# A change to a kernel

A Trainium2 kernel in raw Bass. Each change is traced through the code before it is run; then its result is given, and at the end why.

## The inputs

From the reference program:

~~~python
D_MODEL = 2048
BATCH = 1
SEQ = 256
DEPTH = 1
ROPE_THETA = 500000.0
NORM_EPS = 1e-6
BLOCK = 128
MAX_POS_OFFSET = 1024
MLA_HEADS = D_MODEL // 128
MLA_NOPE = 128
MLA_ROPE = 64
MLA_V = 128
MLA_QK = MLA_NOPE + MLA_ROPE
MLA_KV_RANK = D_MODEL // 4
MLA_WIDTH = MLA_HEADS * MLA_V
DIL_GROUPS = ((128, 1), (512, 4), (2048, 16))
DIL_N_GROUPS = 3
DIL_HEADS = D_MODEL // 256
DIL_HEAD_DIM = 128
DIL_ROT = DIL_HEAD_DIM // 4
DIL_WIDTH = DIL_HEADS * DIL_HEAD_DIM
DIL_QKV = 3 * DIL_N_GROUPS * DIL_WIDTH
IN_SIZES = (MLA_HEADS * MLA_QK, MLA_KV_RANK + MLA_ROPE, MLA_WIDTH, DIL_QKV, DIL_WIDTH, D_MODEL, D_MODEL)
IN_SPLITS = (3072, 3648, 5696, 14912, 15936, 17984)
IN_TOTAL = 20032
DEPTH_2 = 2
N_A_LAYERS = DEPTH_2 // 2
N_B_LAYERS = DEPTH_2 - N_A_LAYERS
HEAD_DIM = 128
N_HEADS = D_MODEL // HEAD_DIM
N_KV_A = 4
GROUP_A = N_HEADS // N_KV_A
IDX_HEADS = 16
IDX_DIM = 64
INDEX_TOPK = 256
PLE_DIM = 256
ROPE_THETA_2 = 10000.0
A_BLOCK = 64
B_BLOCK = 128
LN_EPS = 1e-5
def setup_inputs(seed=0):
    out = dict(first_inputs(seed))
    for name, value in second_inputs(seed + 1).items():
        if name != "x":
            out[name + "_2"] = value
    return out
def setup_inputs(seed=0):
    import zlib
    import numpy as np
    out = dict(_drawn_inputs(seed))
    spreads = {}
    factors = {'g_pre': 4.191, 'g_post': 5.315, 'g_kv': 8.0}
    for name, (base, spread) in spreads.items():
        noise = np.random.default_rng([zlib.crc32(name.encode()), seed]).standard_normal(out[name].shape)
        drawn = base * np.exp(spread * noise) if base else spread * noise
        out[name] = __import__('jax').numpy.asarray(drawn.astype(out[name].dtype))
    for name, factor in factors.items():
        out[name] = (out[name] * factor).astype(out[name].dtype)
    return out
~~~

## The kernel

This version passes the check below. Parts that the changes do not touch are left out, as marked.

~~~python
from contextlib import ExitStack
from collections import deque
import numpy as np
import concourse.bass as bass
from concourse import mybir
F32 = mybir.dt.float32
F32R = mybir.dt.float32r
I32 = mybir.dt.int32
ALU = mybir.AluOpType
ACT = mybir.ActivationFunctionType
AX = mybir.AxisListType.X
T = 256
# ... lines 13 to 53 left out
PARTIAL = (9, 2, 3, 4, 5, GATE0, 6, 7, 8)
# ... lines 55 to 146 left out
A0, A1, A2, A3 = 4, 5, 6, 7
# ... lines 148 to 211 left out
KIND = job_kinds()
# ... lines 213 to 271 left out
    runs, slots = {}, []
    def run(name, cols=512, operand="X", k0=0, k1=KT):
        runs[name] = (cols, operand, k0, k1)
# ... lines 275 to 351 left out
class Order:
    def __init__(self):
        self.plan = weight_plan()
        self.runs, self.slots = product_runs()
# ... lines 356 to 360 left out
        self.at = {x: s for s, x in enumerate(self.slots)}
# ... lines 362 to 374 left out
        self.home, self.before, self.nth = [], [], []
# ... lines 376 to 390 left out
        self.pair, turn, sums = {}, 0, 0
# ... lines 392 to 425 left out
    def counts(self):
        nth = {b: 1 for b in (3, A0, A1, A2, A3)}
        count = {"side": 4, "half": 0}
        self.fill, self.after, self.use, self.half = {}, {}, {}, {}
        self.nat, self.nat_before, self.seen_nat = {}, {}, []
        for kind, a, b in self.walk:
            if kind == "slot":
# ... lines 433 to 438 left out
                if self.slots[a][1] + 2 == self.runs[name][3]:
                    count["half"] += 1
                    self.half[name] = count["half"]
# ... lines 442 to 454 left out
def first_and_second_block(nc, i, out):
    o = Order()
    plan, slots, runs = o.plan, o.slots, o.runs
    fill, after, at, use = o.fill, o.after, o.at, o.use
    ctx = ExitStack()
    place = [0]
    for _, _, _, cols, _ in plan:
        place.append(place[-1] + 256 * cols)
    def sem(name):
        return ctx.enter_context(nc.semaphore(name))
    def sb(name, where, shape, dt=F32):
        return nc.alloc_sbuf_tensor_at(name, shape, dt, offset=where)
    P = [ctx.enter_context(nc.psum_tensor(f"G{n}", [128, 512], F32)) for n in range(4)]
    P += [ctx.enter_context(nc.psum_tensor(f"A{n}", [128, 512], F32)) for n in range(4)]
# ... lines 469 to 471 left out
    XH = sb("XH", 53376, [128, KT, T], F32R)
    XL = sb("XL", 69760, [128, KT, T], F32R)
    FT = sb("FT", 86144, [128, KT, T])
# ... lines 475 to 481 left out
    dil = sb("dil", 120448, [128, 9216])
# ... lines 483 to 488 left out
    sqx = dil[:, 0:4096].rearrange("p (k t) -> p k t", k=KT)
    spare = {n: dil[:, x:x + 1024].rearrange("p (h n) -> p h n", h=2) for n, x in zip(SPARED, (1024, 7744, 2048))}
    cs = dil[:, 4096:6144]
    rst = dil[:, 6656:6912]
    ang = dil[:, 6912:7200].rearrange("p (h f) -> p h f", h=2)
    turns = dil[:, 7200:7488].rearrange("p (h f) -> p h f", h=2)
    inv = dil[:, 7488:7632]
    cols_ = dil[:, 7632:7680]
    mods = dil[:, 7712:7744]
    crow = kept[0:1, 2:4].rearrange("p a h n -> p (a h n)")
    csil = small[:, 0:16]
    BH = sb("BH", 157312, [128, 8, T], F32R)
    BL = sb("BL", 165504, [128, 8, T], F32R)
    dqT = dil[:, 0:3072].rearrange("p (g h t) -> p g h t", g=3, h=4)
    dkT = dil[:, 3072:6144].rearrange("p (g h t) -> p g h t", g=3, h=4)
    dV = dil[:, 6144:9216].rearrange("p (g q n) -> p g q n", g=3, q=2)
    mqT = sb("mqT", 173696, [128, 6, T])
    mkT = sb("mkT", 179840, [128, 4, T])
# ... lines 507 to 510 left out
    rb = [sb(f"rb{n}", 197248 + 512 * n, [128, 128]) for n in range(2)]
    S1 = sb("S_", 198272, [128, 1536])
    PT1 = sb("PT_", 204416, [128, 1536])
    st1 = sb("st_", 210560, [128, 32])
# ... lines 515 to 520 stand in the diff
    Xn = sb("Xn", 173696, [128, 2, D])
    GG = sb("GG", 190080, [128, D])
    pT = sb("pT", 198272, [128, 4, T])
    accg = sb("accg", 202368, [128, D])
# ... lines 525 to 528 left out
    CP = sb("CP", 210560, [128, 3072])
    st2 = sb("st2", 222848, [128, 96])
    pen = sb("pen", 223232, [128, 384])
    kTa = dil[:, 0:1024].rearrange("p (h t) -> p h t", h=4)
    Va = dil[:, 1024:2048].rearrange("p (q n) -> p q n", q=2)
    qTa = dil[:, 2048:3072].rearrange("p (h t) -> p h t", h=4)
    Gd = [dil[:, 3072 + 1024 * n:4096 + 1024 * n].rearrange("p (q n) -> p q n", q=2) for n in range(2)]
    S2 = dil[:, 5120:6656]
    E2 = dil[:, 6656:8192]
    C2 = CP[:, 0:1536]
    PT2 = CP[:, 1536:3072]
    LB = CP[:, 0:D]
# ... lines 541 to 547 stand in the diff
    strict = masks[:, 1, :]
    ln_stats = small[:, 0:48].rearrange("p (h c s) -> p h c s", h=2, c=4)
    ln_mean = small[:, 48:52].rearrange("p (h s) -> p h s", h=2)
    raw_landed = [sem(f"raw_landed{n}") for n in range(NRAW + NADA + OPENING)]
    c_landed, cols_landed, inv_landed, pos_landed = sem("c_landed"), sem("cols_landed"), sem("inv_landed"), sem("pos_landed")
    x_landed = [sem(f"x_landed{n}") for n in range(4)]
    csil_landed, ident_landed, mask_landed = sem("csil_landed"), sem("ident_landed"), sem("mask_landed")
    gk_landed, gp_landed, gb_landed, x2_landed, pT_landed = (sem(f"{n}_landed") for n in ("gk", "gp", "gb", "x2", "pT"))
    strict_landed, lg_landed, lb_landed, pl_landed = (sem(f"{n}_landed") for n in ("strict", "lg", "lb", "pl"))
    spilled = {(layer, c): sem(f"spilled{layer}{c}") for layer in range(2) for c in range(4)}
    out_landed = [sem(f"out_landed{n}") for n in range(4)]
    slot_done, half_done, side_full, squares_summed = (sem(n) for n in ("slot_done", "half_done", "side_full", "squares_summed"))
    moved = [sem(f"moved_G{n}") for n in range(4)] + [sem(f"moved_A{n}") for n in range(4)]
    hi_done, lo_done, modulated, gated = (sem(n) for n in ("hi_done", "lo_done", "modulated", "gated"))
    x_hi, x_lo, side_hi, rows_made, rows_gp = (sem(n) for n in ("x_hi", "x_lo", "side_hi", "rows_made", "rows_gp"))
# ... lines 563 to 569 stand in the diff
    row_squared, rms_sum, rms_root, ln_var, ln_root, ln_ready, row_scaled, gained = (
        sem(n) for n in ("row_squared", "rms_sum", "rms_root", "ln_var", "ln_root", "ln_ready", "row_scaled", "gained"))
    log_made, decayed, ranked, penned = (sem(n) for n in ("log_made", "decayed", "ranked", "penned"))
    ple_added, vector_step, scalar_step = sem("ple_added"), sem("vector_step"), sem("scalar_step")
    def operand(name):
        return {"X": (XH, XL), "C": (CH, CL), "B": (BH, BL), "P": (None, None)}[runs[name][1]]
    def whole_operand(name):
        return pT[:, 2 * int(name[2]):2 * int(name[2]) + 2, :] if name[:2] == "pe" else FT
    def heads4(b, hf):
        return b[:, hf, :].rearrange("p (h d) -> p h d", h=4)
    def score_place(qb, h):
        if qb == 0:
            return A0, h * 128, h * 128
        return (A1, A3)[h // 2], (h % 2) * 256, 512 + h * 256
    def head_tiles(S):
        return [S[:, score_place(qb, h)[2] + 128 * kb:score_place(qb, h)[2] + 128 * kb + 128]
                for qb in range(2) for h in range(4) for kb in range(qb + 1)]
    def transposed(job):
        if job[0] == "d":
            return (dqT, dkT)[job[2] == "k"][:, int(job[3])].rearrange("p h t -> p (h t)")
        if job[0] == "m":
            p = int(job[3])
            return (mqT[:, 3 * p:3 * p + 3, :] if job[2] == "q" else mkT[:, 2 * p:2 * p + 2, :]).rearrange("p h t -> p (h t)")
        if job[0:2] == "qi":
            c = int(job[2])
            return qiT[:, 3 * c:3 * c + (3, 3, 2)[c], :].rearrange("p h t -> p (h t)")
        return (qTa if job[1] == "q" else kTa)[:, :, :].rearrange("p h t -> p (h t)")
    def rope_parts(job):
        kind = KIND[job]
        if job == "kpe":
            return [(kpe[:, hf, 0:64].rearrange("p (h d) -> p h d", h=1), 0,
                     kpe[:, hf, 128:192].rearrange("p (h d) -> p h d", h=1), 1, R_MLA) for hf in range(2)]
# ... lines 602 to 614 left out
    def rope_views(job, hf):
        src, off, dst, heads, (f0, r) = rope_parts(job)[hf]
        late = KIND[job] == "qi" or job == "key" or job[0] in "ka"
        late = late and job != "kpe"
        width = 2 * r * heads
        x = src[:, :, off:off + 2 * r].rearrange("p h (s r) -> p h s r", s=2)
        ta = (rc if late else ra)[hf][:, 0:width].rearrange("p (h s r) -> p h s r", h=heads, s=2)
        tb = (rd if late else rb)[hf][:, 0:width].rearrange("p (h s r) -> p h s r", h=heads, s=2)
        c = cosT[:, hf, f0:f0 + r][:, None, None, :].to_broadcast([128, heads, 2, r])
        s = sinT[:, hf, f0:f0 + r][:, None, :].to_broadcast([128, heads, r])
        return x, ta, tb, c, s, dst.rearrange("p h (s r) -> p h s r", s=2)
    def shift_no(k):
        return next(o.ordinal[n] for n in range(len(plan)) if plan[n][0] == "ada"
# ... lines 628 to 633 stand in the diff
        return at[({"r1": "gd3", "r2": "aq3", "r3": "pg03", "r4": "bv3"}[job], 2 * j)]
    def last_slot(name):
        return at[(name, runs[name][3] - 2)]
    def ple_rows(job):
        return last_slot({"mx": "om3", "nx0": "oo3", "nx1": "oa3", "nx2": "ob3"}["mx" if job[:2] == "mx" else job])
    def mask_of(kind, qb, nk):
        return masks[:, kind, 128 * qb:128 * qb + nk]
# ... lines 641 to 647 left out
    def tensor_program():
        pe = nc.tensor
        def first_rows():
            pe.wait_ge(c_landed, 16)
            pe.wait_ge(ones_set, 1)
            for n in range(4):
                pe.matmul(P[A0 + n][:, :], ones[0:1, :], crow[:, 512 * n:512 * n + 512],
                          start=True, stop=True).then_inc(side_full, 1)
        def open_products():
            for kk in range(2):
                pe.wait_ge(h_ready, kk + 1)
                for x, n in enumerate(STARTED[:OPENING]):
# ... lines 660 to 673 left out
        def operand_ready(name, k):
# ... lines 675 to 680 left out
            elif name == "od0":
                for h in (k, k + 1):
                    bank, nth, _ = fill[(f"dil{h // 4}", 6 * (h % 4) + 5)][0]
# ... lines 684 to 699 left out
        def slot(s):
# ... lines 701 to 717 left out
            for kk, hf in ((0, 0), (1, 0), (0, 1), (1, 1)) if ends else ((0, 0), (0, 1), (1, 0), (1, 1)):
                k = k0 + kk
                acc = P[use[name][hf][0]][:, 0:cols]
                half = slice(hf * 128, (hf + 1) * 128)
                w = slice(kk * cols, (kk + 1) * cols)
                if s in o.whole:
                    ins = pe.matmul(acc, whole_operand(name)[:, k, half], raw[o.home[n]][:, w],
                                    start=(k == start), stop=(k == end - 1))
                else:
                    wh, wl = whi[o.rank[s] % NSPL][:, w], wlo[o.rank[s] % NSPL][:, w]
                    pe.matmul(acc, xh[:, k, half], wh, start=(k == start), stop=False)
                    pe.matmul(acc, xh[:, k, half], wl, start=False, stop=False)
                    ins = pe.matmul(acc, xl[:, k, half], wh, start=False, stop=(k == end - 1))
# ... lines 731 to 733 left out
        def transposes(f, srcs):
            bank, nth, _ = f
            pe.wait_ge(moved[bank], nth - 1)
            for n, a in enumerate(srcs):
                ins = pe.transpose(P[bank][0:a.shape[1], 128 * n:128 * n + 128], a, ident[:, :])
            ins.then_inc(side_full, 1)
        def rows_to_heads(job, step):
            kind, b = KIND[job], nat[o.nat[job]]
# ... lines 742 to 754 left out
            for n, f in enumerate(fill[(job, step)]):
                transposes(f, srcs[4 * n:4 * n + 4])
        def scores_wait(job):
            kind = KIND[job]
            if kind == "dil":
                jobs = [f"d{job[3]}{x}{g}" for g in range(3) for x in "qk"]
            elif job[0] == "m":
                jobs = [f"m{job[3]}{x}{p}" for x in "qk" for p in range(2)]
            elif kind == "att":
                jobs = ["ka", f"aq{job[3]}"] if job == "att0" else [f"aq{job[3]}"]
            else:
                jobs = [f"bq{job[2]}", f"bk{job[2]}"]
            for x in jobs:
                for bank, nth, _ in fill[(x, 0 if KIND[x] in ("copy", "mk") else 1)]:
                    pe.wait_ge(moved[bank], nth)
            if job == "mla0":
                bank, nth, _ = fill[("kpe", 2)][0]
                pe.wait_ge(moved[bank], nth)
        def scores(job, pairs):
            scores_wait(job)
            for bank, nth, _ in fill[(job, 0)]:
                pe.wait_ge(moved[bank], nth - 1)
            for qb in range(2):
                for h in range(4):
                    bank, x, _ = score_place(qb, h)
                    nk = 128 * (qb + 1)
                    ps = pairs(h, slice(qb * 128, qb * 128 + 128), nk)
                    for n, (l, r) in enumerate(ps):
# ... lines 783 to 788 stand in the diff
            for n, f in enumerate(fill[(job, step)]):
                transposes(f, tiles[4 * n:4 * n + 4])
        def weighted_values(job, step, PT, v):
            for bank, nth, _ in fill[(job, step - 1)]:
                pe.wait_ge(moved[bank], nth)
            for bank, nth, _ in fill[(job, step)]:
                pe.wait_ge(moved[bank], nth - 1)
            n = 0
            for qb in range(2):
                for h in range(4):
                    for kb in range(qb + 1):
                        ins = pe.matmul(P[A0 + qb][:, h * 128:(h + 1) * 128], PT[:, n * 128:(n + 1) * 128], v(h, kb),
                                        start=(kb == 0), stop=(kb == qb))
                        n += 1
                ins.then_inc(side_full, 1)
        def heads_turned(job, step, S, pv):
            rows = S[:, 0:1024].rearrange("p (q n) -> p q n", q=2)
            for bank, nth, _ in fill[(job, pv)]:
                pe.wait_ge(moved[bank], nth)
            for p, f in enumerate(fill[(job, step)]):
                transposes(f, [rows[:, qb, h * 128:(h + 1) * 128] for h in (2 * p, 2 * p + 1) for qb in range(2)])
# ... lines 810 to 817 stand in the diff
                weights_turned(job, step, S, 3)
            elif step == 5 and job[0] == "m":
                pe.wait_ge(mv_copied, after[(f"m{n}k1", 0, "mv_copied")])
                weighted_values(job, step, PT, lambda h, kb: mV[:, kb, h * 128:(h + 1) * 128])
            elif step == 5:
# ... lines 823 to 825 left out
                weighted_values(job, step, PT, lambda h, kb: Va[:, kb, n * 128:(n + 1) * 128])
            elif step == 7:
                heads_turned(job, step, S, 5)
        def stick(job, step):
            if step == 0:
                scores(job, lambda h, q, nk: [(qTa[:, h, q], kTa[:, h, 0:nk])])
            elif step == 8:
                weights_turned(job, step, S2, 7)
            elif step == 9:
                for bank, nth in use[f"bv{job[2]}"]:
                    pe.wait_ge(moved[bank], nth)
                weighted_values(job, step, PT2, lambda h, kb: Va[:, kb, h * 128:(h + 1) * 128])
            elif step == 11:
                heads_turned(job, step, S2, 9)
        def dilated(job, step):
            h, x = step // 6, step % 6
            f = fill[(job, step)]
            if x == 0:
                if h == 0:
                    scores_wait(job)
                for bank, nth, _ in f:
                    pe.wait_ge(moved[bank], nth - 1)
                for qb, g in [(a, b) for a in range(2) for b in range(3)]:
                    nk = 128 * (qb + 1)
                    bank, c = (A0, g * 128) if qb == 0 else ((A1, g * 256) if g < 2 else (A3, 0))
                    ins = pe.matmul(P[bank][:, c:c + nk], dqT[:, g, h, qb * 128:(qb + 1) * 128],
                                    dkT[:, g, h, 0:nk], start=True, stop=True)
                    if (qb, g) in ((0, 2), (1, 1), (1, 2)):
                        ins.then_inc(side_full, 1)
            elif x == 3:
                weights_turned(job, step, S1, step - 1)
            elif x == 4:
# ... lines 858 to 865 left out
                for n in range(9):
                    qb, g, kb = (0, n, 0) if n < 3 else (1, (n - 3) // 2, (n - 3) % 2)
                    ins = pe.matmul(P[A0][:, qb * 128:qb * 128 + 128], PT1[:, n * 128:(n + 1) * 128],
                                    dV[:, g, kb, h * 128:(h + 1) * 128], start=(n in (0, 3)), stop=(n in (2, 8)))
                ins.then_inc(side_full, 1)
# ... lines 871 to 874 left out
        def new_rows(job, step):
# ... lines 876 to 878 left out
            else:
                src, k = Xn, 2 * step
                part_job, c = f"np{job[2]}", step // 2
                pe.wait_ge(rows_made, after[(part_job, c, "rows_made")] + 4)
                if c and part_job != "np0":
# ... lines 884 to 902 stand in the diff
                if step == 1:
                    rows_to_heads(job, step)
            elif kind in ("copy", "mk"):
# ... lines 906 to 910 left out
            elif kind == "dil":
# ... lines 912 to 914 left out
            elif kind == "lat" and step == 2:
                b = nat[o.nat["kv0"]]
                pe.wait_ge(lat_normed, 1)
                for n, f in enumerate(fill[(job, step)]):
                    transposes(f, [b[:, hf, (2 * n + j) * 128:(2 * n + j + 1) * 128] for j in range(2) for hf in range(2)])
            elif kind == "kpe" and step == 2:
                pe.wait_ge(doubled, 1)
                transposes(fill[(job, step)][0], [kpe[:, hf, 128:256] for hf in range(2)])
# ... lines 923 to 925 left out
            elif kind == "topk" and fill[(job, step)]:
                index_scores(step)
            elif kind == "gg":
# ... lines 929 to 932 left out
                pe.matmul(P[bank][:, :], ones[:, :], accg[:, 512 * step:512 * step + 512],
                          start=True, stop=True).then_inc(side_full, 1)
            elif kind == "xr":
# ... lines 936 to 938 left out
                for n, f in enumerate(fill[(job, step)]):
# ... lines 940 to 943 left out
        for n in range(2):
            pe.wait_ge(sq_added, n + 1)
            for k in range(4):
                ins = pe.matmul(P[3][:, 0:T], ones[:, :], sqx[:, 8 * n + k, :], start=(n + k == 0), stop=(n + k == 4))
        ins.then_inc(squares_summed, 1)
        for _ in range(12):
            pe.matmul(P[2][:, 0:T], ones[:, :], sqx[:, 0, :], start=True, stop=True)
# ... lines 951 to 956 left out
    def scalar_program():
# ... lines 958 to 963 left out
        def squares(n):
            ac.wait_ge(x_landed[n], 16)
            s4 = slice(4 * n, 4 * n + 4)
            ac.activation(sqx[:, s4, :], FT[:, s4, :], ACT.Square).then_inc(squared, 1)
        def silu_of_c(n):
            ac.wait_ge(side_full, n + 1)
            ac.activation(cs[:, 512 * n:512 * n + 512], P[A0 + n][:, :], ACT.Silu).then_inc(moved[A0 + n], 1)
# ... lines 971 to 986 left out
        def product_done(name, hf):
            if hf == 0:
                ac.wait_ge(half_done, o.half[name])
            else:
                ac.wait_ge(slot_done, last_slot(name) + 1)
        def nat_room(name):
# ... lines 993 to 998 left out
            elif prev == "kv0":
                ac.wait_ge(side_full, fill[("lat", 2)][1][2])
            elif prev == "qi2":
                ac.wait_ge(side_full, fill[("key", 2)][0][2])
            elif kind == "mk":
                ac.wait_ge(side_full, fill[(prev, 0)][0][2])
                ac.wait_ge(mv_copied, after[(prev, 0, "mv_copied")])
            else:
                ac.wait_ge(side_full, fill[(prev, 0 if kind == "copy" else 1)][1][2])
# ... lines 1008 to 1031 left out
        def move_rows(name, dst, func=ACT.Copy):
            cols = runs[name][0]
            for hf in range(2):
                product_done(name, hf)
                bank = use[name][hf][0]
                ac.activation(dst[:, hf, 0:cols], P[bank][:, 0:cols], func).then_inc(moved[bank], 1)
        def move(name):
# ... lines 1039 to 1045 left out
            elif name == "kv1":
                b = nat[o.nat["kv0"]]
                for hf in range(2):
# ... lines 1049 to 1051 left out
                    ac.activation(kpe[:, hf, 0:64], P[bank][:, 224:288], ACT.Copy).then_inc(moved[bank], 1)
# ... lines 1053 to 1083 left out
        def move_part(name):
# ... lines 1085 to 1087 left out
            for hf in range(2):
                product_done(name, hf)
                bank = use[name][hf][0]
                dst = part[PARTIAL.index(n)][:, hf, :] if g == 0 else spare[n][:, hf, :]
                if g == 0 and hf == 0 and n in STARTED[-OPENING:]:
                    ac.wait_ge(slot_done, OPENING)
                ac.activation(dst, P[bank][:, :], ACT.Copy).then_inc(moved[bank], 1)
        def turned_rows(job, step, dst):
            bank, nth, no = fill[(job, step)][0]
            n = min(512, dst.shape[1])
            ac.wait_ge(side_full, no)
            ac.activation(dst[:, 0:n], P[bank][:, 0:n], ACT.Copy).then_inc(moved[bank], 1)
        def weights_moved(job, step, PT):
            for n in (0, 2):
                bank, nth, no = fill[(job, step)][n]
                w = min(512, PT.shape[1] - 512 * n) if KIND[job] != "dil" or n == 0 else 128
                ac.wait_ge(side_full, no)
                ac.activation(PT[:, 512 * n:512 * n + w], P[bank][:, 0:w], ACT.Copy).then_inc(moved[bank], 1)
        def heads_moved(job, step, tile0):
            bank, nth, no = fill[(job, step)][0]
            ac.wait_ge(side_full, no)
            ac.activation(FT[:, tile0:tile0 + 2, :], P[bank][:, :].rearrange("p (h n) -> p h n", h=2),
                          ACT.Copy).then_inc(moved[bank], 1)
        def exponentials(job, step):
            n, S, PT, st, scale = att_kind(job)
            qb = step - 2
            nk = 128 * (qb + 1)
            ac.wait_ge(negmaxed, after[(job, 1, "negmaxed")] - 1 + qb)
            for h in range(4):
                so = score_place(qb, h)[2]
                x = 4 * qb + h
                ins = ac.activation(S[:, so:so + nk], S[:, so:so + nk], ACT.Exp, bias=st[:, 8 + x:9 + x], scale=scale,
                                    accum_out=st[:, 16 + x:17 + x])
            ins.then_inc(exped, 1)
        def dilated(job, step):
            h, x = step // 6, step % 6
# ... lines 1124 to 1131 left out
            elif x == 5:
                bank, nth, no = fill[(job, step)][0]
                k = 4 * int(job[3]) + h
                ac.wait_ge(side_full, no)
                ac.activation(BH[:, k, :], P[bank][:, 0:256], ACT.Copy).then_inc(side_hi, 1)
        def stick(job, step):
            blocks = [slice(512 * m, 512 * m + 512) for m in range(3)]
            if step == 1:
                for m, sl in enumerate(blocks):
                    ac.wait_ge(moved[fill[(job, 0)][m][0]], fill[(job, 0)][m][1])
                    stick_step[m] = own(ac.activation(E2[:, sl], S2[:, sl], ACT.Abs))
            elif step == 2:
                for m, sl in enumerate(blocks):
                    ac.wait_ge(scalar_step, stick_step[m])
                    stick_step[m] = own(ac.activation(E2[:, sl], E2[:, sl], ACT.Exp, scale=-1.0))
            elif step == 3:
                for m, sl in enumerate(blocks):
# ... lines 1149 to 1157 left out
        def new_tiles(job, step):
            k = 4 * int(job[2]) + 2 * step if job[:2] == "mx" else 2 * step
            bank, nth, no = fill[(job, step)][0]
            ac.wait_ge(side_full, no)
# ... lines 1162 to 1173 left out
        def latent(step):
# ... lines 1175 to 1182 left out
            elif step == 2:
                for n, (bank, nth, no) in enumerate(fill[("lat", 2)]):
                    ac.wait_ge(side_full, no)
# ... lines 1186 to 1202 left out
        def piece(job, step):
# ... lines 1204 to 1213 left out
            elif kind == "att":
                n, S, PT, _, _ = att_kind(job)
# ... lines 1216 to 1234 left out
            elif kind == "silu":
                dst, name = (dG, "d0z") if job == "sd" else (mG[0], "m0z")
# ... lines 1237 to 1248 left out
            elif kind == "topk" and fill[(job, step)]:
                bank, nth, no = fill[(job, step)][0]
                ac.wait_ge(side_full, no)
# ... lines 1252 to 1289 left out
    def vector_program():
        ve = nc.vector
# ... lines 1292 to 1296 left out
        def take(n):
# ... lines 1298 to 1305 left out
            if kind == "ada":
                f = c0 // 128
                if o.ordinal[n] == 1:
                    ve.wait_ge(cols_landed, 16)
                    ve.wait_ge(moved[A3], 1)
# ... lines 1311 to 1318 left out
            dst = accg[:, c0 - 4096:c0 - 4096 + 512]
# ... lines 1320 to 1342 left out
        def norm_rows(k, n):
            ve.tensor_tensor(FT[:, k:k + n, :], FT[:, k:k + n, :],
                             rst[:, None, :].to_broadcast([128, n, T]), ALU.mult).then_inc(normed, 1)
# ... lines 1346 to 1349 left out
        def product_done(name, hf):
            if hf == 0:
                ve.wait_ge(half_done, o.half[name])
            else:
                ve.wait_ge(slot_done, last_slot(name) + 1)
        def nat_room(name):
            prev = o.nat_before[name]
            if prev == "kv0":
                ve.wait_ge(side_full, fill[("lat", 2)][1][2])
            elif prev is not None:
                ve.wait_ge(side_full, fill[(prev, 1)][1][2])
# ... lines 1361 to 1385 left out
        def move(name):
# ... lines 1387 to 1402 left out
            elif name[:2] == "om":
                c = int(name[2])
                for hf in range(2):
                    dst = GL[0][:, hf, 512 * c:512 * c + 512]
# ... lines 1407 to 1410 left out
                    ve.tensor_tensor(dst, P[bank][:, :], dst, ALU.mult).then_inc(moved[bank], 1)
# ... lines 1412 to 1426 left out
            elif name[:2] == "oo":
                c = int(name[2])
                s = slice(512 * c, 512 * c + 512)
# ... lines 1430 to 1474 left out
        def turned_rows(job, step, dst):
            bank, nth, no = fill[(job, step)][1]
            w = dst.shape[1] - 512
            ve.wait_ge(side_full, no)
            ve.tensor_copy(dst[:, 512:512 + w], P[bank][:, 0:w]).then_inc(moved[bank], 1)
        def weights_moved(job, step, PT):
            bank, nth, no = fill[(job, step)][1]
            ve.wait_ge(side_full, no)
            ve.tensor_copy(PT[:, 512:1024], P[bank][:, :]).then_inc(moved[bank], 1)
        def heads_moved(job, step, tile0):
            bank, nth, no = fill[(job, step)][1]
            ve.wait_ge(side_full, no)
            ve.tensor_copy(FT[:, tile0 + 2:tile0 + 4, :],
                           P[bank][:, :].rearrange("p (h n) -> p h n", h=2)).then_inc(moved[bank], 1)
        def attention(job, step):
            n, S, PT, st, scale = att_kind(job)
            if step == 1:
                if job == "att0":
                    ve.wait_ge(penned, 2)
                for qb in range(2):
                    nk = 128 * (qb + 1)
                    for h in range(4):
                        bank, x, so = score_place(qb, h)
                        f = fill[(job, 0)][0 if qb == 0 else 1 + h // 2]
                        if qb == 0 and h == 0 or qb == 1 and h in (0, 2):
                            ve.wait_ge(side_full, f[2])
                        mask = mask_of(0, qb, nk) if job[0] == "m" else pen[:, 128 * qb:128 * qb + nk]
                        ins = ve.tensor_tensor_reduce(S[:, so:so + nk], P[bank][:, x:x + nk], mask, 1.0, -3e38,
                                                      ALU.add, ALU.max, st[:, 4 * qb + h:4 * qb + h + 1])
                        if qb == 0 and h == 3 or qb == 1 and h in (1, 3):
                            ins.then_inc(moved[bank], 1)
                    ve.wait_ge(moved[f[0]], f[1])
                    ve.tensor_scalar(st[:, 8 + 4 * qb:12 + 4 * qb], st[:, 4 * qb:4 * qb + 4], -scale, None,
                                     ALU.mult).then_inc(negmaxed, 1)
            elif step == 3:
                ve.wait_ge(exped, after[(job, 3, "exped")])
# ... lines 1511 to 1513 left out
            elif step == 6:
                rows = S[:, 0:1024].rearrange("p (q n) -> p q n", q=2)
# ... lines 1516 to 1521 left out
                for qb in range(2):
                    bank, nth, no = fill[(job, 5)][qb]
                    ve.wait_ge(side_full, no)
# ... lines 1525 to 1532 left out
        def dilated(job, step):
            h, x = step // 6, step % 6
            u = int(job[3])
            if x == 1:
                if u == 0 and h == 0:
                    ve.wait_ge(mask_landed, 16)
                for f, so, w, g0, ng, m0 in zip(fill[(job, step - 1)], (0, 384, 896), (128, 256, 256), (1, 1, 3),
                                                (3, 2, 1), (0, 128, 128)):
                    ve.wait_ge(side_full, f[2])
                    ve.tensor_tensor(S1[:, so:so + ng * w].rearrange("p (g n) -> p g n", g=ng),
# ... lines 1543 to 1554 left out
            elif x == 4:
# ... lines 1556 to 1562 left out
                ve.wait_ge(side_full, no)
# ... lines 1564 to 1573 left out
        def stick(job, step):
            c = int(job[2])
            if step == 1:
                if c == 0:
                    ve.wait_ge(strict_landed, 16)
                for f, so, nh, nk, m0 in zip(fill[(job, 0)], (0, 512, 1024), (4, 2, 2), (128, 256, 256), (0, 128, 128)):
                    ve.wait_ge(side_full, f[2])
                    ve.scalar_tensor_tensor(
                        out=S2[:, so:so + 512].rearrange("p (h n) -> p h n", h=nh),
                        in0=P[f[0]][:, :].rearrange("p (h n) -> p h n", h=nh), scalar=128 ** -0.5,
                        in1=strict[:, m0:m0 + nk][:, None, :].to_broadcast([128, nh, nk]),
                        op0=ALU.mult, op1=ALU.add).then_inc(moved[f[0]], 1)
            elif step in (4, 5, 6):
                m = step - 4
                sl = slice(512 * m, 512 * m + 512)
# ... lines 1589 to 1593 left out
                for so in range(512 * m, 512 * m + 512, w):
                    back = E2[:, so:so + w][:, ::-1]
                    t = own(ve.tensor_tensor_scan(C2[:, so:so + w][:, ::-1], back, back, 0.0, ALU.add, ALU.max))
                ve.wait_ge(vector_step, t)
                ins = ve.tensor_tensor(S2[:, sl], S2[:, sl], C2[:, sl], ALU.subtract)
# ... lines 1599 to 1602 left out
            elif step == 10:
# ... lines 1604 to 1606 left out
                for qb in range(2):
                    bank, nth, no = fill[(job, 9)][qb]
                    ve.wait_ge(side_full, no)
                    ve.tensor_tensor(rows[:, qb, :], P[bank][:, :], Gd[c % 2][:, qb, :], ALU.mult).then_inc(moved[bank], 1)
            elif step == 11:
                heads_moved(job, step, 4 * c)
        def index_rows(step):
            qb = 0 if step < 8 else 1
# ... lines 1615 to 1626 stand in the diff
                    else:
                        ve.wait_ge(*sum_at)
                        ins = ve.scalar_tensor_tensor(out=w, in0=src, scalar=wi[:, qb, h:h + 1], in1=w,
                                                      op0=ALU.mult, op1=ALU.add)
                    if x < 512 // nk - 1:
                        sum_at[:] = vector_step, own(ins)
                    else:
                        ins.then_inc(ranked, 1)
                        sum_at[:] = ranked, after[("topk", step, "ranked")]
                return
            if step in (4, 16):
                ve.wait_ge(*sum_at)
                sum_at[:] = vector_step, own(ve.tensor_tensor(w, w, mask_of(0, qb, nk), ALU.add))
# ... lines 1640 to 1644 left out
            if step in (7, 19):
                p = pen[:, 128 * qb:128 * qb + nk]
# ... lines 1647 to 1649 left out
                ve.tensor_tensor(p, p, mask_of(0, qb, nk), ALU.add).then_inc(penned, 1)
# ... lines 1651 to 1656 left out
        def latent(step):
# ... lines 1658 to 1670 left out
            else:
                for n, (bank, nth, no) in enumerate(fill[("lat", 2)]):
# ... lines 1673 to 1675 left out
        def doubled_rows(job, step):
            b = kpe if job == "kpe" else nat[o.nat["qi2"]]
            x = 128 if job == "kpe" else 384
# ... lines 1679 to 1685 left out
            elif step == 1:
                ve.wait_ge(roped, after[(job, 0, "roped")])
                for hf in range(2):
                    ins = ve.tensor_copy(b[:, hf, x + 64:x + 128], b[:, hf, x:x + 64])
# ... lines 1690 to 1704 stand in the diff
            if step == 1:
                ve.wait_ge(pos_landed, 64)
                ve.wait_ge(inv_landed, 16)
# ... lines 1708 to 1726 left out
        def gate_rows(c):
            s = slice(512 * c, 512 * c + 512)
            bank, nth, no = fill[("gg", c)][0]
            ve.wait_ge(side_full, no)
# ... lines 1731 to 1746 left out
        def centred(c, hf):
            s = slice(512 * c, 512 * c + 512)
# ... lines 1749 to 1766 left out
        def new_rows(job, c):
            s = slice(512 * c, 512 * c + 512)
# ... lines 1769 to 1833 left out
        ve.tensor_scalar(rst, P[3][:, 0:T], 1.0 / D, EPS, ALU.mult, ALU.add).then_inc(moved[3], 1)
# ... lines 1835 to 1851 left out
    def gpsimd_program():
        gp = nc.gpsimd
# ... lines 1854 to 1871 left out
        def piece(job, step):
            kind = KIND[job]
            if kind in ("qk", "mq", "qi", "kpe", "key"):
                if step == 0:
                    rope(job)
            elif kind == "mk":
# ... lines 1878 to 1881 left out
                if m:
                    gp.wait_ge(side_full, fill[(f"mla{m - 1}", 5)][1][2])
# ... lines 1884 to 1889 left out
            elif kind == "p1":
# ... lines 1891 to 1894 left out
                gp.memset(kz[:, :, :], 0.0).then_inc(kz_set, 1)
# ... lines 1896 to 1903 left out
                gp.dma_start(pT[:, :, :], i["pT"]).then_inc(pT_landed, 16)
            elif kind == "p3":
                gp.wait_ge(rows_made, 8)
# ... lines 1907 to 1913 stand in the diff
                gp.dma_start(LB, i["ln_b_2"][step:step + 1, :].to_broadcast([128, D])).then_inc(lb_landed, 16)
            elif kind == "np" and job != "np0" and step:
                layer = int(job[2]) - 1
                s = slice(512 * step, 512 * step + 512)
# ... lines 1918 to 1935 left out
        gp.memset(ones[:, :], 1.0).then_inc(ones_set, 1)
# ... lines 1937 to 1977 left out
def kernel(**inputs):
# ... lines 1979 to 1984 left out
    given["xT"] = np.ascontiguousarray(np.asarray(inputs["x"])[0].reshape(T, KT, 128).transpose(2, 1, 0))
# ... lines 1986 to 2001 left out
~~~

## The check

Each version is built for the chip and then run in the instruction-level simulator with its race detector on. The run must end, and the outputs must be finite and agree with the reference within bounds. A version can fail by a data race, a semaphore race, a deadlock, NaN or inf, wrong values, a read of memory that it has not written, or a refusal by the build. The simulator fills memory that was never written with NaN and refuses most reads of bytes that still belong to an earlier tile.

## Change 1, to the kernel above

~~~diff
--- before.py
+++ after.py
@@ -515,6 +515,7 @@
     CH = sb("CH", 210688, [128, 4, T], F32R)
     CL = sb("CL", 214784, [128, 4, T], F32R)
     kz = sb("kz", 218880, [128, 2, T])
+    kr2 = sb("kr2", 220928, [128, T])[:, :]
     gk = PT1[:, 0:512]
     kpe = S1[:, 1024:1536].rearrange("p (h n) -> p h n", h=2)
     GL = [dil[:, 4096 * n:4096 * n + 4096].rearrange("p (q n) -> p q n", q=2) for n in range(2)]
@@ -541,7 +542,7 @@
     PL = CP[:, D:3072].rearrange("p (q n) -> p q n", q=2)
     LG = GG
     score_sum = C2[:, 0:512].rearrange("p (q t) -> p q t", q=2)
-    kzi = C2[:, 512:1024].rearrange("p (q t) -> p q t", q=2)
+    ki2 = C2[:, 512:768]
     qiT = FT[:, 8:16, :]
     wi = st2[:, 32:64].rearrange("p (h n) -> p h n", h=2)
     m8 = st2[:, 64:80].rearrange("p (h n) -> p h n", h=2)
@@ -563,7 +564,7 @@
     squared, sq_added, rst_root, normed, h_ready = (
         sem(n) for n in ("squared", "sq_added", "rst_root", "normed", "h_ready"))
     csil_done, ang_done, ang_abs, ang_cos, tables = (sem(n) for n in ("csil_done", "ang_done", "ang_abs", "ang_cos", "tables"))
-    ones_set, kz_set, kzi_set = sem("ones_set"), sem("kz_set"), sem("kzi_set")
+    ones_set, kz_set = sem("ones_set"), sem("kz_set")
     cos_done, roped, doubled, negmaxed, exped, silued, mv_copied = (
         sem(n) for n in ("cos_done", "roped", "doubled", "negmaxed", "exped", "silued", "mv_copied"))
     lat_squared, lat_sum, lat_root, lat_normed = (sem(n) for n in ("lat_squared", "lat_sum", "lat_root", "lat_normed"))
@@ -628,6 +629,9 @@
                     and plan[n][2] == 128 * (k if k < 2 else k | 1))
     def row_source(job):
         return {"kpe": "kv1", "key": "qi2", "lat": "kv1"}.get(job, job)
+    def index_heads(step):
+        g, n = (8 * (step // 2), 8) if step < 4 else (4 * ((step - 8) // 2), 4)
+        return range(g + step % 2, g + n, 2)
     def moved_count(name, hf):
         return use[name][hf]
     def tile_reader(job, j):
@@ -783,6 +787,28 @@
                         ins = pe.matmul(P[bank][:, x:x + nk], l, r, start=(n == 0), stop=(n == len(ps) - 1))
                     if (qb, h) in ((0, 3), (1, 1), (1, 3)):
                         ins.then_inc(side_full, 1)
+        def latent_scores(job):
+            scores_wait(job)
+            for bank, nth, _ in fill[(job, 0)]:
+                pe.wait_ge(moved[bank], nth - 1)
+            q = slice(0, 128)
+            for h in range(4):
+                acc = P[A0][:, h * 128:(h + 1) * 128]
+                pe.matmul(acc, mqT[:, 3 * (h // 2) + h % 2, q], mkT[:, h, 0:128], start=True, stop=False)
+                ins = pe.matmul(acc, mqT[:, 3 * (h // 2) + 2, q], kz[:, h % 2, 0:128], start=False, stop=True)
+            ins.then_inc(side_full, 1)
+            q = slice(128, 256)
+            for pair in ((0, 3), (1, 2)):
+                for h in pair:
+                    bank, x, _ = score_place(1, h)
+                    pe.matmul(P[bank][:, x:x + 256], mqT[:, 3 * (h // 2) + h % 2, q], mkT[:, h, :], start=True, stop=False)
+                for h in pair:
+                    bank, x, _ = score_place(1, h)
+                    half = slice(64 * (h % 2), 64 * (h % 2) + 64)
+                    ins = pe.matmul(P[bank][:, x:x + 256], mqT[half, 3 * (h // 2) + 2, q], kr2[half, :],
+                                    start=False, stop=True)
+                    if pair == (1, 2):
+                        ins.then_inc(side_full, 1)
         def weights_turned(job, step, S, count):
             pe.wait_ge(exped, after[(job, count, "exped")])
             tiles = head_tiles(S) if KIND[job] != "dil" else [S[:, n * 128:(n + 1) * 128] for n in range(9)]
@@ -810,8 +836,7 @@
         def attention(job, step):
             n, S, PT, _, _ = att_kind(job)
             if step == 0 and job[0] == "m":
-                scores(job, lambda h, q, nk: [(mqT[:, 3 * (h // 2) + h % 2, q], mkT[:, h, 0:nk]),
-                                              (mqT[:, 3 * (h // 2) + 2, q], kz[:, h % 2, 0:nk])])
+                latent_scores(job)
             elif step == 0:
                 scores(job, lambda h, q, nk: [(qTa[:, h, q], kTa[:, n, 0:nk])])
             elif step == 4:
@@ -884,19 +909,25 @@
                     pe.wait_ge(rows_gp, after[(part_job, c, "rows_gp")])
             transposes(fill[(job, step)][0], [src[:, hf, (k + j) * 128:(k + j + 1) * 128] for j in range(2) for hf in range(2)])
         def index_scores(step):
-            qb, g = (0, 4 * step) if step < 4 else (1, 2 * (step - 8))
+            if step % 2:
+                return
+            qb = 0 if step < 4 else 1
             nk = 128 * (qb + 1)
             if step == 0:
                 for x in (("qi0", 1), ("qi1", 1), ("qi2", 1), ("key", 2)):
                     for bank, nth, _ in fill[x]:
                         pe.wait_ge(moved[bank], nth)
-            bank, nth, _ = fill[("topk", step)][0]
-            pe.wait_ge(moved[bank], nth - 1)
+            for r in range(2):
+                bank, nth, _ = fill[("topk", step + r)][0]
+                pe.wait_ge(moved[bank], nth - 1)
             for x in range(512 // nk):
-                h = g + x
-                ins = pe.matmul(P[bank][:, x * nk:(x + 1) * nk], qiT[:, h // 2, qb * 128:(qb + 1) * 128],
-                                kzi[:, h % 2, 0:nk], start=True, stop=True)
-            ins.then_inc(side_full, 1)
+                for r in range(2):
+                    h = index_heads(step + r)[x]
+                    half = slice(64 * r, 64 * r + 64)
+                    ins = pe.matmul(P[fill[("topk", step + r)][0][0]][:, x * nk:(x + 1) * nk],
+                                    qiT[half, h // 2, qb * 128:(qb + 1) * 128], ki2[half, 0:nk], start=True, stop=True)
+                    if x == 512 // nk - 1:
+                        ins.then_inc(side_full, 1)
         def piece(job, step):
             kind = KIND[job]
             if kind in ("qk", "mq", "qi"):
@@ -1615,12 +1646,10 @@
             nk = 128 * (qb + 1)
             w = score_sum[:, qb, 0:nk]
             if fill[("topk", step)]:
-                g = 4 * step if qb == 0 else 2 * (step - 8)
                 bank, nth, _ = fill[("topk", step)][0]
                 m = step % 2
                 ve.wait_ge(moved[bank], nth)
-                for x in range(512 // nk):
-                    h = g + x
+                for x, h in enumerate(index_heads(step)):
                     src = S2[:, 512 * m + x * nk:512 * m + (x + 1) * nk]
                     if h == 0:
                         ins = ve.tensor_scalar(w, src, wi[:, qb, 0:1], None, ALU.mult)
@@ -1690,15 +1719,12 @@
                 ins.then_inc(doubled, 1)
             else:
                 bank, nth, no = fill[(job, 2)][0]
-                dst = kz if job == "kpe" else kzi
                 ve.wait_ge(side_full, no)
                 if job == "kpe":
                     ve.wait_ge(kz_set, 1)
-                else:
-                    ve.wait_ge(kzi_set, 1)
-                for r in range(2):
-                    ins = ve.tensor_copy(dst[64 * r:64 * r + 64, r, :], P[bank][64 * r:64 * r + 64, 0:256])
-                ins.then_inc(moved[bank], 1)
+                    for r in range(2):
+                        ve.tensor_copy(kz[64 * r:64 * r + 64, r, :], P[bank][64 * r:64 * r + 64, 0:256])
+                ve.tensor_copy(kr2 if job == "kpe" else ki2, P[bank][:, 0:256]).then_inc(moved[bank], 1)
         def rotary(step):
             flat = "p h f -> p (h f)"
             af, kf = ang.rearrange(flat), turns.rearrange(flat)
@@ -1907,7 +1933,6 @@
                 gp.wait_ge(slot_done, last_slot("qi0") + 1)
                 gp.dma_start(strict, i["masks"][:, 4, :]).then_inc(strict_landed, 16)
                 gp.dma_start(LG[:, :], i["ln_g_2"][0:1, :].to_broadcast([128, D])).then_inc(lg_landed, 16)
-                gp.memset(kzi, 0.0).then_inc(kzi_set, 1)
             elif kind == "lb":
                 for f in fill[("st3", 11) if step else ("att3", 7)]:
                     gp.wait_ge(moved[f[0]], f[1])
~~~

### Trace

1. Hunks in order.
   - 515: new `kr2` at byte 220928, [128, 256] fp32.
   - 541: `kzi` (512 words of `C2`) becomes `ki2` (`C2[:, 512:768]`).
   - 563: semaphore `kzi_set` goes.
   - 628: new `index_heads`.
   - 783: new `latent_scores`, with K=64 products for `qb` 1 into A1 and A3.
   - 810: `attention` step 0 calls it for "m" jobs.
   - 884: `index_scores` issues two steps at the even one, on partition halves.
   - 1615: the vector sum loops over `index_heads`.
   - 1690: the last step of the doubled rows writes `kz` and `kr2`, or `ki2`.
   - 1907: the gpsimd memset of `kzi` goes.

2. Space for `kr2`. `kz` covers 218880 + 2048 = 220928, and `kr2` runs to 221952. `st2` starts at 222848 and `st1` ends at 210688, where `CH` starts. One overlap is with `CP` (210560 to 222848), which `kz`, `CH` and `CL` already alias. The part of `CP` over `kr2` is the tail of `PL` and `PT2`. Can those be filled before the last `kr2` read? `kz` lies under `PL` and `PT2` too, and its last read used to come just before the third increment of `mla` step 0. The last `kr2` read is now the instruction carrying that third increment. A wait that covered `kz` through `side_full` therefore covers `kr2`. The `PL` load itself is left out.

3. Contents of `kr2`. The transposed `kpe[:, hf, 128:256]` carries 64 rope columns and their copy, so bank rows 0-63 and 64-127 both hold the key. The old code relied on this in `P[bank][64 * r:64 * r + 64, 0:256]`. The new `ve.tensor_copy(kr2 ..., P[bank][:, 0:256])` writes all 128 partitions and 256 columns. Every byte is written before reading, and no memset is needed.

4. Signal on that copy. The two `kz` copies carry no increment and the `kr2` copy raises `moved[bank]`. PE waits in `scores_wait("mla0")` for `moved[bank] >= nth` on `("kpe", 2)`. VectorE is a strict FIFO queue and the signalling instruction is the last of three that write disjoint bytes, so the count stands for all three. It is still exactly one increment per fill. The DRAIN after each DVE op keeps the next from starting until the pipe is empty, which supports the order.

5. `ki2` without `kzi_set`. Bytes 212608 to 213632 lie in `CH`. Who used them earlier? PE read `CH` as operand "C". The copy waits `ve.wait_ge(side_full, no)` for the key transposes, which PE issues after those products, and MATMULs complete in program order. The writers of `CH` were waited on by PE before it read. The removed wait also implied gpsimd's `rows_made` and `slot_done` waits, but its protected effect was the memset, now gone. `strict` and `LG` have their own semaphores. `score_sum` is words 0-511 and `ki2` starts at 512, so they are disjoint.

6. `latent_scores`, `qb` 0. Four heads write A0 columns 0, 128, 256 and 384; each is start then accumulate, finished before the next start. `kz[:, h % 2, 0:128]` is zero in the other half because of the memset behind `kz_set`. One increment follows h=3.

7. `latent_scores`, `qb` 1. `score_place(1, h)` gives h0 A1/0, h1 A1/256, h2 A3/0, h3 A3/256. Pair (0, 3) does full products into A1 and A3, then h0 rows 0-63 into A1 and h3 rows 64-127 into A3. Can two row tiles hit one bank at once? The Trainium skill's PSUM page says such writes collide and that software must prevent it; here adjacent tiles use A1 and A3. Pair (1, 2) opens with full-array products, then h1 rows 64-127 into A1 and h2 rows 0-63 into A3, again different banks.

8. `first_mm` bits. Within a pair each bank has one open group. The start of h1 in A1 clears bits only after the h0 group has stopped; h2 against h3 in A3 is the same. Finished data is not erased.

9. Increments. Old: A0, A1, A3. New: after h3 of `qb` 0, then h1 (A1), then h2 (A3), in the order of `fill[(job, 0)]`. At the second count h0 and h1 are complete; at the third, h3 and h2. Could h2's tile finish before h1's and raise the count early? The tensor engine page states that MATMULs are monotone in start and end even across tiles, which closes it. The vector engine may read A1 while h2 writes A3, and the banks differ.

10. Operands. `mqT[half, 3*(h//2)+2, q]` and `kr2[half, :]` both start at partition 0 or 64, legal row positions. The third tile holds the even head's rope part in 0-63 and the odd head's in 64-127, the same pairing that `kz[:, h % 2]` selected.

11. `index_heads`. Steps 0, 1, 2, 3 give {0,2,4,6}, {1,3,5,7}, {8,10,12,14}, {9,11,13,15}. Step 8 gives {0,2}, step 9 {1,3}, step 15 {13,15}. Lengths 4 and 2 equal `512 // nk`. Head 0 comes first in steps 0 and 8, so `if h == 0` initialises each sum. Parity equals r, matching `qiT[half, h // 2]`. PE column x and vector x use the same list. `ranked` still rises once per step. Only the summation order changes, at rounding level.

12. `index_scores` in time. Step 0 waits both banks to `nth - 1`, issues x=0..3 with r alternating, and increments at x=3 for r=0, then r=1. The count thus rises in step order, and r=0 has finished all four. Steps 1 and 3 return. Are the banks of step and step+1 different? The bank choice of these fills is left out. With one bank the second wait would require a move of the first fill before it was issued, so the scheme needs alternation. Step+1's fill is moved forward past anything between the two walk entries; another side fill there would shift `side_full` numbering. The walk is also left out, and nothing printed puts such a fill there.

13. Reuse of `S2` halves. PE only fills earlier; the scalar copy still waits its own count, and the vector sum waits `moved[bank]`. Step 2 on PE waits on `moved` again, so no bank is overwritten unread. The scalar copy of steps 0 and 1 needs nothing PE issues later, so no cycle appears. `ki2` is overwritten later by the `LB` load and the `stick` scan, both after VectorE has consumed every topk fill.

14. Weighing. No printed line fails. The riskiest access is the pair of K=64 products in different row tiles, closed by pair orders (0, 3) and (1, 2), which always land in A1 and A3. The remaining risk is the unseen bank choice and walk order for paired topk steps, which could give a deadlock or a race. The forecast is a pass.

Verdict before the run: it passes the check (chance of passing: 82 in 100).

### Result

The version failed with a data race.

~~~text
PsumBankConflict: PSUM bank conflict (core 0): PE WRITE(A1) and the earlier PE WRITE(A1) both use PSUM bank 5, partitions 0-31, and nothing orders them: the earlier instruction is PE instruction #1689 and engine PE is only synchronized with PE instructions through #1652. PSUM collision: two Tensor Engine matmuls from different row tiles (stationary operands at SBUF partitions 0 and 64, tiling mode 64x128) write the same PSUM bank quadrant (partitions 0-127 and 0-127) without ordering. The PE array runs different row tiles of one tiling mode concurrently; on trn2 this is NRT error 1004 (PSUM_COLLISION) at 4 or more fp32 columns per matmul and silently wrong sums at 1-2 columns.
Prior Instruction I-2203 :  PE Matmult out=[dt.float32@A1_set:[[512, 128], [1, 256]]] in=[dt.float32@kr2_96_set:[[256, 64], [1, 256]], dt.float32@mqT_81_set+640:[[1536, 64], [1, 128]]] start_tensor_calc=False stop_tensor_calc=True tile_size=(64, 128) tile_position=(0, 0) 
Current Instruction I-2207 :  PE Matmult out=[dt.float32@A1_set+256:[[512, 128], [1, 256]]] in=[dt.float32@kr2_96_set+16384:[[256, 64], [1, 256]], dt.float32@mqT_81_set+98944:[[1536, 64], [1, 128]]] start_tensor_calc=False stop_tensor_calc=True tile_size=(64, 128) tile_position=(64, 0)  update:S[side_full]++1
~~~

## Trying a fix

PE instruction #1689, I-2203, is h0's K=64 product: `kr2` rows 0-63, A1 columns 0-255. I-2207 is h1's: `kr2+16384` is partition 64, and `A1_set+256` is h1's half of the same bank. `for pair in ((0, 3), (1, 2)):` puts I-2204 to I-2206 between them, but none of them is a wait; PE is synchronized only through #1652. Different row tiles may run together, so distance in the queue is no order. Step 7 compared only the banks inside each pair. A3 has the same fault: h3 at 64, then h2 at 0. The repair must make PE wait for both products of the first pair before the second. A separate semaphore keeps the `side_full` numbering and the score layout that other engines share. In `index_scores`, each fill uses one row tile, and `moved` waits separate fills.

~~~diff
--- before.py
+++ after.py
@@ -565,5 +565,5 @@
         sem(n) for n in ("squared", "sq_added", "rst_root", "normed", "h_ready"))
     csil_done, ang_done, ang_abs, ang_cos, tables = (sem(n) for n in ("csil_done", "ang_done", "ang_abs", "ang_cos", "tables"))
-    ones_set, kz_set = sem("ones_set"), sem("kz_set")
+    ones_set, kz_set, tile_done = sem("ones_set"), sem("kz_set"), sem("tile_done")
     cos_done, roped, doubled, negmaxed, exped, silued, mv_copied = (
         sem(n) for n in ("cos_done", "roped", "doubled", "negmaxed", "exped", "silued", "mv_copied"))
@@ -788,4 +788,5 @@
                     if (qb, h) in ((0, 3), (1, 1), (1, 3)):
                         ins.then_inc(side_full, 1)
+        tiled = [0]
         def latent_scores(job):
             scores_wait(job)
@@ -800,4 +801,7 @@
             q = slice(128, 256)
             for pair in ((0, 3), (1, 2)):
+                if pair == (1, 2):
+                    tiled[0] += 2
+                    pe.wait_ge(tile_done, tiled[0])
                 for h in pair:
                     bank, x, _ = score_place(1, h)
@@ -808,6 +812,5 @@
                     ins = pe.matmul(P[bank][:, x:x + 256], mqT[half, 3 * (h // 2) + 2, q], kr2[half, :],
                                     start=False, stop=True)
-                    if pair == (1, 2):
-                        ins.then_inc(side_full, 1)
+                    ins.then_inc(side_full if pair == (1, 2) else tile_done, 1)
         def weights_turned(job, step, S, count):
             pe.wait_ge(exped, after[(job, count, "exped")])
~~~

Both products of the first pair raise `tile_done`, and PE waits for two more counts per job before it touches A1 or A3 again. The wait needs only earlier PE instructions, so it adds no cycle, and the next job's increments follow it. `tile_done` takes the place of the dropped `kzi_set` in the semaphore total. `side_full` keeps three counts per job. The main risk is a fault that the first one hid in the paired topk steps, whose banks and walk order are left out. Chance of passing: 79 in 100.

The patched version passed the check.

The run confirms that the wait clears the reported pair in A1 and the like pair in A3; the patched version was not run on a chip. It cures the fault and keeps the K=64 products. The wait also holds back h1's and h2's full products, though the report names only K=64 products. "The repair must make PE wait" is too strong: `(A1, A3)[h // 2]` in `score_place` is another place, where each row tile could get its own bank.

## Why change 1 failed

The PSUM page of the Trainium skill gives the deciding rule: different row tiles may not access one bank at the same time, and software must order them.

Before the change, `kz[:, h % 2, 0:nk]` was a full-height operand, zero in the other head's half, so no row tiles arose.

The page's error is for simultaneous writes. Whether the full-array products in between keep these writes apart on a chip was not run.

The trace in hindsight. Step 7 raised the right rule, then closed with "here adjacent tiles use A1 and A3" and "again different banks". It assumed, unstated, that the full products opening the next pair order the earlier row tile before the later one. Listing (tile, bank) over both pairs would have shown it: (0, A1), (64, A3), (64, A1), (0, A3), with no wait between.

Step 9's monotone start and end establishes completion order for the count. It does not show that two writes never overlap, so it could not close this either. Step 14 repeated the mistake by naming the pair orders as the closing line. The risk that step 14 left open, the bank choice and walk order of the paired topk steps, did not show in the patched version's run.

Step 4 leaned on the DRAIN for order. The VectorE page says the DRAIN does not make a same-engine read-after-write safe, so the DRAIN alone does not show that the earlier copies have landed, although the strict FIFO and the signal on the last copy remain as stated. The message names no fault there.

To carry over. When products are split into row tiles, list for each its row tile, PSUM bank and 32-partition quadrants. Where two different row tiles of one tiling mode meet one bank and quadrant, check that a wait or an explicit drain between them covers the earlier product. Different columns, or full-array matmuls issued in between, did not count as order in this check.
